# A change to a kernel

A Trainium2 kernel in raw Bass. Each change is traced through the code before it is run; then its result is given, and at the end why.

## The inputs

From the reference program:

~~~python
D_MODEL = 2048
BATCH = 1
SEQ = 256
DEPTH = 1
HEAD_DIM = 128
N_HEADS = D_MODEL // HEAD_DIM
H_A = N_HEADS // 2
H_B = N_HEADS - H_A
D_A = H_A * HEAD_DIM
D_B = H_B * HEAD_DIM
D_PROJ = 3 * D_A + 3 * D_B + H_B
DILATED_PATTERNS = ((128, 1), (512, 4), (2048, 16))
NUM_BUCKETS = 32
MAX_DISTANCE = 2048
FOX_BLOCK = 128
D_FF = ((8 * D_MODEL // 3 + 127) // 128) * 128
RMS_EPS = 1e-6
NEG_INF = -1e30
ATTN_SCALE = HEAD_DIM ** -0.5
kernel_name = "hybrid_dilated_fox_macaron"
_drawn_inputs = setup_inputs
def setup_inputs(seed: int = 0) -> dict:
    key = jax.random.key(seed)
    ks = jax.random.split(key, 17)
    f32 = jnp.float32
    def gain(k, shape):
        return (1.0 + 0.02 * jax.random.normal(k, shape)).astype(f32)
    x = jax.random.normal(ks[0], (BATCH, SEQ, D_MODEL), f32)
    ffn1_norm = gain(ks[1], (DEPTH, D_MODEL))
    ffn1_w_in = jax.random.normal(ks[2], (DEPTH, D_MODEL, 2 * D_FF), f32) * D_MODEL ** -0.5
    ffn1_w_out = jax.random.normal(ks[3], (DEPTH, D_FF, D_MODEL), f32) * D_FF ** -0.5
    mix_norm = gain(ks[4], (DEPTH, D_MODEL))
    w_in = jax.random.normal(ks[5], (DEPTH, D_MODEL, D_PROJ), f32) * D_MODEL ** -0.5
    q_norm_a = gain(ks[6], (DEPTH, HEAD_DIM))
    k_norm_a = gain(ks[7], (DEPTH, HEAD_DIM))
    q_norm_b = gain(ks[8], (DEPTH, HEAD_DIM))
    k_norm_b = gain(ks[9], (DEPTH, HEAD_DIM))
    forget_bias = (jnp.linspace(1.0, 4.0, H_B, dtype=f32)[None, :]
                   + 0.1 * jax.random.normal(ks[10], (DEPTH, H_B), f32))
    rel_bias_table = 0.5 * jax.random.normal(ks[11], (NUM_BUCKETS, H_A), f32)
    w_out = jax.random.normal(ks[12], (DEPTH, D_A + D_B, D_MODEL), f32) * (D_A + D_B) ** -0.5
    ffn2_norm = gain(ks[13], (DEPTH, D_MODEL))
    ffn2_w_in = jax.random.normal(ks[14], (DEPTH, D_MODEL, 2 * D_FF), f32) * D_MODEL ** -0.5
    ffn2_w_out = jax.random.normal(ks[15], (DEPTH, D_FF, D_MODEL), f32) * D_FF ** -0.5
    return {"x": x, "ffn1_norm": ffn1_norm, "ffn1_w_in": ffn1_w_in, "ffn1_w_out": ffn1_w_out,
            "mix_norm": mix_norm, "w_in": w_in, "q_norm_a": q_norm_a, "k_norm_a": k_norm_a,
            "q_norm_b": q_norm_b, "k_norm_b": k_norm_b, "forget_bias": forget_bias,
            "rel_bias_table": rel_bias_table, "w_out": w_out, "ffn2_norm": ffn2_norm,
            "ffn2_w_in": ffn2_w_in, "ffn2_w_out": ffn2_w_out}
def setup_inputs(seed=0):
    import zlib
    import numpy as np
    out = dict(_drawn_inputs(seed))
    spreads = {}
    factors = {'ffn1_norm': 6.069,
     'mix_norm': 6.224,
     'q_norm_a': 8.0,
     'k_norm_a': 8.0,
     'q_norm_b': 8.0,
     'k_norm_b': 8.0,
     'ffn2_norm': 7.337}
    for name, (base, spread) in spreads.items():
        noise = np.random.default_rng([zlib.crc32(name.encode()), seed]).standard_normal(out[name].shape)
        drawn = base * np.exp(spread * noise) if base else spread * noise
        out[name] = __import__('jax').numpy.asarray(drawn.astype(out[name].dtype))
    for name, factor in factors.items():
        out[name] = (out[name] * factor).astype(out[name].dtype)
    return out
~~~

## The kernel

This version passes the check below. Parts that the changes do not touch are left out, as marked.

~~~python
import math
from contextlib import ExitStack
import numpy as np
import concourse.bass as bass
from concourse import mybir
P = 128
D_MODEL, SEQ, HEAD_DIM = 2048, 256, 128
D_FF = ((8 * D_MODEL // 3 + 127) // 128) * 128
KT = D_MODEL // P
FT = D_FF // P
TB = SEQ // P
H_A = H_B = 8
# ... lines 13 to 18 left out
PATTERNS = ((128, 1), (512, 4), (2048, 16))
VEC = 384
W = 512
UNITS = -(-D_FF // W)
UNIT_W = [min(W, D_FF - W * j) for j in range(UNITS)]
IN_HALVES = KT // 2
N_OUT = D_MODEL // W
PASSES = 2
GROUPS = N_HEADS // 4
N_QKV = 3 * GROUPS
RAW_SLOTS, QKV_RAW_SLOTS, SLOTS, ACT_SLOTS = 6, 3, 4, 4
ACT_PAIRS = -(-FT // 2)
T1, B11, G0, T2, B21, T3, G1, B22, T4, U0 = 0, 2, 4, 6, 8, 10, 12, 14, 16, 18
UNIT_HALVES = 22
LOAD = {"B11": 0, "B12": 1, "B22": 2, "G0": 3, "B21": 4, "G1": 5, "U0": 6, "U1": 7}
IN, OUT = [0, 0], [0, 0]
IN_LEN = 2 * IN_HALVES + UNIT_HALVES * (UNITS - 1)
OUT[0] = IN[0] + IN_LEN
QKV = OUT[0] + PASSES * FT
WO = QKV + N_QKV * IN_HALVES
IN[1] = WO + N_OUT * IN_HALVES
OUT[1] = IN[1] + IN_LEN
END = OUT[1] + PASSES * FT
IN_P, OUT_P = [0, 0], [0, 0]
OUT_P[0] = 8 * UNITS
QKV_P = OUT_P[0] + PASSES * ACT_PAIRS
WO_P = QKV_P + N_QKV * 4
IN_P[1] = WO_P + N_OUT * 4
OUT_P[1] = IN_P[1] + 8 * UNITS
END_P = OUT_P[1] + PASSES * ACT_PAIRS
def unit_half(u, j):
    return IN[u] + (2 * IN_HALVES + UNIT_HALVES * (j - 1) if j else 0)
def raw_slot(n):
    for first, slots in ((OUT_P[1], RAW_SLOTS), (IN_P[1], RAW_SLOTS), (QKV_P, QKV_RAW_SLOTS), (OUT_P[0], RAW_SLOTS), (0, RAW_SLOTS)):
        if n >= first:
# ... lines 54 to 60 stand in the diff
def logit_slot(head):
    return IN_HALVES * (3 * (head // 4) + 2) + 6 + 2 * (head % 4)
def layer(nc, io, out):
    f32, f32r = mybir.dt.float32, mybir.dt.float32r
    ALU, ACT, AX = mybir.AluOpType, mybir.ActivationFunctionType, mybir.AxisListType
    ctx = ExitStack()
    with ctx:
# ... lines 68 to 73 left out
        x = sb("x", [P, TB, D_MODEL])
# ... lines 75 to 77 left out
        whi = sb("whi", [P, SLOTS, 2 * W], f32r)
        wlo = sb("wlo", [P, SLOTS, 2 * W], f32r)
        raw_at = place[0]
        raw = sb("raw", [P, RAW_SLOTS, 4 * W])
        tsum_at = place[0]
        tsum = sb("tsum", [P, 4 * W])
        gset = sb("gset", [P, 2, TB, W])
        p1s = sb("p1s", [P, W])
# ... lines 86 to 88 left out
        ident = sb("ident", [P, P])
# ... lines 90 to 111 left out
        aw_hi = sb("aw_hi", [P, ACT_SLOTS, 2, SEQ], f32r)
        aw_lo = sb("aw_lo", [P, ACT_SLOTS, 2, SEQ], f32r)
# ... lines 114 to 123 left out
        mult = sb("mult", [P, 3 * P])
# ... lines 125 to 139 left out
        bank = [ctx.enter_context(nc.psum_tensor(f"bank{i}", [P, W], f32)) for i in range(8)]
        acc = [bank[4:6], bank[6:8]]
        turn_bank, logit_bank, probT_bank, o_bank = bank[0:4]
        out_banks = [bank[4:6], bank[6:8], bank[0:2], bank[2:4]]
# ... lines 144 to 155 left out
        def sem(name):
            return ctx.enter_context(nc.semaphore(name))
        raw_full = [sem(f"raw_full{s}") for s in range(RAW_SLOTS)]
        def piece_half(n, i, n_el):
            return raw[:, raw_slot(n), i * n_el:(i + 1) * n_el]
# ... lines 161 to 163 left out
        def act_slot(u, c, p):
            return ((PASSES * u + c) * ACT_PAIRS + p) % ACT_SLOTS
        weights_hi, weights_lo, weights_used = sem("weights_hi"), sem("weights_lo"), sem("weights_used")
        x_loaded = [sem(f"x_loaded{c}") for c in range(N_OUT)]
        gains_loaded, gains2_loaded, f_loaded, vec_loaded, mixer_loaded, vec_stored, vec_copied = (
            sem(n) for n in ("gains_loaded", "gains2_loaded", "f_loaded", "vec_loaded", "mixer_loaded", "vec_stored", "vec_copied"))
        small_set, ident_zero, ident_ready, table_warm = (sem(n) for n in ("small_set", "ident_zero", "ident_ready", "table_warm"))
        gains_psum, gains_ready, gqk_ready, vec_psum, vec_ready, wf_hi_ready, wf_ready, fT_ready = (
            sem(n) for n in ("gains_psum", "gains_ready", "gqk_ready", "vec_psum", "vec_ready", "wf_hi_ready", "wf_ready", "fT_ready"))
        x_updated, x_psum, x_hi, x_ready = (sem(n) for n in ("x_updated", "x_psum", "x_hi", "x_ready"))
        ss_done, xss_ready, xms_ready, rstd_ready = (sem(n) for n in ("ss_done", "xss_ready", "xms_ready", "rstd_ready"))
        silu_done, act_f_done, act_psum, act_copied, aw_hi_ready, aw_ready = (
            sem(n) for n in ("silu_done", "act_f_done", "act_psum", "act_copied", "aw_hi_ready", "aw_ready"))
        xg_ready, s_summed, s_hi, s_ready = (sem(n) for n in ("xg_ready", "s_summed", "s_hi", "s_ready"))
        sums_done, copied, w_done, gate_added, c11_done = (
            sem(n) for n in ("sums_done", "copied", "w_done", "gate_added", "c11_done"))
        sq_done, hss_ready, hms_ready, hr_ready, hsc_ready, qn_ready, qk_psum, qkT_ready, v_ready = (
            sem(n) for n in ("sq_done", "hss_ready", "hms_ready", "hr_ready", "hsc_ready", "qn_ready", "qk_psum", "qkT_ready", "v_ready"))
        f_psum, f_copied, f_added, f_z_ready, f_m_ready, f_exped, f_logged, nlf_ready = (
            sem(n) for n in ("f_psum", "f_copied", "f_added", "f_z_ready", "f_m_ready", "f_exped", "f_logged", "nlf_ready"))
        ncum_psum, ncum_ready, row_psum, d_built = (sem(n) for n in ("ncum_psum", "ncum_ready", "row_psum", "d_built"))
        logit_psum, logit_ready, max_ready, nmax_ready, exp_ready, den_ready, rden_ready, prob_ready = (
# ... lines 186 to 192 stand in the diff
            def free(n):
                for u in range(2):
                    if IN_P[u] <= n < OUT_P[u]:
                        j, i = (n - IN_P[u]) // 8, (n - IN_P[u]) % 8
                        if j == 0:
                            return weights_lo, IN[u] + 2 * i + 2
                        if i == LOAD["B11"]:
                            return sums_done, 4 * ((UNITS - 1) * u + j)
                        last = {LOAD["B21"]: B21, LOAD["B12"]: T3, LOAD["B22"]: B22, LOAD["G0"]: G0, LOAD["G1"]: G1, LOAD["U0"]: U0, LOAD["U1"]: U0 + 2}[i]
                        return weights_lo, unit_half(u, j) + last + 2
                    end = (QKV_P, END_P)[u]
                    if OUT_P[u] <= n < end:
                        c, q = (n - OUT_P[u]) // ACT_PAIRS, (n - OUT_P[u]) % ACT_PAIRS
                        return weights_lo, OUT[u] + FT * c + min(2 * q + 2, FT)
                return weights_lo, QKV + 2 * (n - QKV_P) + 2
            def piece(n, src, tiles, w):
                slot = raw_slot(n)
                before = [m for m in range(n) if raw_slot(m) == slot]
                if before:
                    sem_free, value = free(before[-1])
                    sp.wait_ge(sem_free, value)
                sp.dma_start(raw[:, slot, 0:tiles * w].rearrange("p (k f) -> p k f", k=tiles), src).then_inc(raw_full[slot], 16)
            x_rows = io["x"][0].rearrange("(b p) d -> p b d", p=P)
            for u in range(2):
                w_in = io[f"ffn{u + 1}_w_in"][0].rearrange("(k p) f -> p k f", p=P)
                w_out = io[f"ffn{u + 1}_w_out"][0].rearrange("(t p) d -> p t d", p=P)
                for j in range(UNITS):
                    n, w = IN_P[u] + 8 * j, UNIT_W[j]
                    gate, up = slice(W * j, W * j + w), slice(D_FF + W * j, D_FF + W * j + w)
                    if j == 0:
                        for q in range(4):
                            if u == 0:
# ... lines 225 to 231 stand in the diff
                        piece(n + LOAD["B11"], w_in[:, 8:12, up], 4, w)
                        piece(n + LOAD["B12"], w_in[:, 8:12, gate], 4, w)
                        piece(n + LOAD["B22"], w_in[:, 12:16, gate], 4, w)
                        piece(n + LOAD["G0"], w_in[:, 0:4, gate], 4, w)
                        piece(n + LOAD["B21"], w_in[:, 12:16, up], 4, w)
                        piece(n + LOAD["G1"], w_in[:, 4:8, gate], 4, w)
                        piece(n + LOAD["U0"], w_in[:, 0:4, up], 4, w)
                        piece(n + LOAD["U1"], w_in[:, 4:8, up], 4, w)
                n = OUT_P[u]
                for c in range(PASSES):
                    for t in range(0, FT, 2):
                        tiles = min(2, FT - t)
                        piece(n, w_out[:, t:t + tiles, 2 * W * c:2 * W * (c + 1)], tiles, 2 * W)
                        n += 1
                if u == 0:
                    w_mix = io["w_in"][0].rearrange("(k p) f -> p k f", p=P)
                    for g in range(GROUPS):
                        for r in range(3):
                            col = (g // 2) * 3 * D_A + r * D_A + (g % 2) * W
                            for q in range(4):
                                piece(n, w_mix[:, 4 * q:4 * q + 4, col:col + W], 4, W)
                                n += 1
                    w_o = io["w_out"][0].rearrange("(k p) d -> p k d", p=P)
                    for c, i in WO_ORDER[0::2]:
                        piece(n, w_o[:, 2 * i:2 * i + 4, W * c:W * c + W], 4, W)
# ... lines 257 to 263 stand in the diff
        def _(pool):
            pool.memset(neg_half[:], -0.5).then_inc(small_set, 1)
            pool.memset(warm[:], 0.0).then_inc(small_set, 1)
            pool.memset(ident[:], 0.0).then_inc(ident_zero, 1)
            pool.wait_ge(ident_zero, 1)
            pool.affine_select(out=ident[:], in_=ident[:], compare_op=ALU.not_equal, fill=1.0, base=0,
                               pattern=[[-1, P]], channel_multiplier=1).then_inc(ident_ready, 1)
# ... lines 271 to 277 left out
            def x_power(s):
                pool.wait_ge(xms_ready, s + 1)
                pool.tensor_tensor(rstd[:, s, :], xms[:, s, :], neg_half[:, 0:TB], ALU.pow).then_inc(rstd_ready, 1)
# ... lines 281 to 286 left out
            pool.wait_ge(weights_lo, OUT[0])
            pool.dma_start(wf[:], io["w_in"][0].rearrange("(k p) f -> p k f", p=P)[:, :, 6 * D_A:6 * D_A + H_B]).then_inc(f_loaded, 16)
            pool.dma_start(f_bias[:], io["forget_bias"].to_broadcast([P, H_B])).then_inc(f_loaded, 16)
            pool.dma_start(mult[:], io["c_mult"]).then_inc(mixer_loaded, 16)
            pool.dma_start(causal[:], io["c_causal"]).then_inc(mixer_loaded, 16)
            pool.dma_start(upper[:], io["c_upper"]).then_inc(mixer_loaded, 16)
            pool.wait_ge(weights_lo, QKV)
            pool.wait_ge(vec_copied, 16)
            for b in range(TB):
# ... lines 296 to 299 left out
            for m in range(2 * GROUPS):
                pool.wait_ge(hms_ready, m + 1)
                pool.tensor_tensor(hr[:], hms[:], neg_half[:].rearrange("p (b i) -> p b i", b=TB), ALU.pow).then_inc(hr_ready, 1)
            x_power(2)
        @block.tensor
        def _(pe):
            mm = nc.tensor.matmul
            def half(h, banks, ks, w, stationary, k_total):
                pe.wait_ge(weights_lo, h + 1)
                slot = h % SLOTS
                for i, k in enumerate(ks):
                    hi, lo = whi[:, slot, i * w:(i + 1) * w], wlo[:, slot, i * w:(i + 1) * w]
                    for b in range(TB):
                        tok = slice(b * P, (b + 1) * P)
                        mm(banks[b][:, 0:w], stationary[:, k, 0, tok], hi, start=k == 0, stop=False, skip_group_check=True)
                        mm(banks[b][:, 0:w], stationary[:, k, 0, tok], lo, start=False, stop=False, skip_group_check=True)
# ... lines 316 to 321 stand in the diff
                else:
                    pe.wait_ge(x_loaded[n], 16)
                before = 16 * s + 4 * (n if s else n - 1)
                if before > 0:
                    pe.wait_ge(x_ready, before)
                banks = x_turn_banks(s, n)
                for i in range(4):
                    for b in range(TB):
                        last = nc.tensor.transpose(banks[i // 2][:, (i % 2) * SEQ + b * P:(i % 2) * SEQ + (b + 1) * P],
                                                   x[:, b, (4 * n + i) * P:(4 * n + i + 1) * P], ident[:])
                last.then_inc(x_psum, 1)
            def act_turn(u, j):
                pe.wait_ge(act_f_done, 2 * (UNITS * u + j + 1))
                if UNITS * u + j:
                    pe.wait_ge(act_copied, ACT_PAIRS * u + 2 * j)
                banks = act_turn_banks(j)
                for i in range(UNIT_W[j] // P):
                    for b in range(TB):
                        last = nc.tensor.transpose(banks[i // 2][:, (i % 2) * SEQ + b * P:(i % 2) * SEQ + (b + 1) * P],
                                                   gset[:, j % 2, b, i * P:(i + 1) * P], ident[:])
                last.then_inc(act_psum, 1)
            def small_products():
                pe.wait_ge(gains2_loaded, 6 * 16)
                rows = 2 * KT + 4
                nc.tensor.transpose(bank[6][:, 0:rows], gain_rows2[:], ident[0:rows, 0:rows]).then_inc(gains_psum, 1)
                pe.wait_ge(vec_loaded, 48)
                mm(bank[7][0:H_A, 0:VEC], table[:], one_hot[:], start=True, stop=True).then_inc(vec_psum, 1)
            def form(h, bank_out, stationary, w, start):
                for i in range(2):
                    pe.wait_ge(weights_lo, h + i + 1)
                    slot = (h + i) % SLOTS
                    for k in range(2):
                        hi, lo = whi[:, slot, k * w:(k + 1) * w], wlo[:, slot, k * w:(k + 1) * w]
                        st_hi, st_lo = stationary(2 * i + k, 0), stationary(2 * i + k, 1)
                        mm(bank_out[:, 0:w], st_hi, hi, start=start and i == 0 and k == 0, stop=False, skip_group_check=True)
                        mm(bank_out[:, 0:w], st_hi, lo, start=False, stop=False, skip_group_check=True)
                        last = mm(bank_out[:, 0:w], st_lo, hi, start=False, stop=i == 1 and k == 1, skip_group_check=True)
                    last.then_inc(weights_used, 1)
            def plain(h, k, banks, starts, w, last_k):
                pe.wait_ge(weights_lo, h + 1)
                slot = h % SLOTS
                for i in range(2):
                    hi, lo = whi[:, slot, i * w:(i + 1) * w], wlo[:, slot, i * w:(i + 1) * w]
                    for b in range(TB):
                        tok = slice(b * P, (b + 1) * P)
                        mm(banks[b][:, 0:w], xs[:, k + i, 0, tok], hi, start=starts[b] and k + i == 0, stop=False, skip_group_check=True)
                        mm(banks[b][:, 0:w], xs[:, k + i, 0, tok], lo, start=False, stop=False, skip_group_check=True)
                        last = mm(banks[b][:, 0:w], xs[:, k + i, 1, tok], hi, start=False, stop=k + i == last_k, skip_group_check=True)
                last.then_inc(weights_used, 1)
            def plain_unit(u):
                Y, V, Z, X = unit_banks(0)
# ... lines 373 to 384 left out
            def unit(u, j):
                Y, V, Z, X = unit_banks(j)
# ... lines 387 to 408 left out
                form(base + B22, Z, lambda k, t: sf[:, 3, k, t, :], w, False)
                pe.wait_ge(w_done, first + 1)
                form(base + T4, Y, lambda k, t: xs[:, 12 + k, t, blk1], w, False)
                for i in range(4):
                    plain(base + U0 + i, 2 * i, (V, Y), (False, False), w, 7)
            def ffn_out(u):
# ... lines 415 to 421 stand in the diff
                        pe.wait_ge(weights_lo, h + 1)
                        for b in range(TB):
                            tok = slice(b * P, (b + 1) * P)
                            st_hi, st_lo = aw_hi[:, a, k % 2, tok], aw_lo[:, a, k % 2, tok]
                            for i in range(2):
                                hi, lo = whi[:, slot, i * W:(i + 1) * W], wlo[:, slot, i * W:(i + 1) * W]
                                mm(banks[i][b][:], st_hi, hi, start=k == 0, stop=False, skip_group_check=True)
                                mm(banks[i][b][:], st_hi, lo, start=False, stop=False, skip_group_check=True)
                                last = mm(banks[i][b][:], st_lo, hi, start=False, stop=k == FT - 1, skip_group_check=True)
                        last.then_inc(weights_used, 1)
                        if c == 0 and k == 3:
# ... lines 433 to 438 stand in the diff
                    pe.wait_ge(qkT_ready, 2 * m + r)
                for i in range(2):
                    for b in range(TB):
                        last = nc.tensor.transpose(turn_bank[:, i * SEQ + b * P:i * SEQ + (b + 1) * P],
                                                   qn[:, b, (2 * r + i) * P:(2 * r + i + 1) * P], ident[:])
                last.then_inc(qk_psum, 1)
            def forget_product():
                pe.wait_ge(wf_ready, 1)
                pe.wait_ge(x_ready, 32)
                for k in range(KT):
                    mm(o_bank[0:2 * H_B, 0:SEQ], wfs[:, k].rearrange("p a h -> p (a h)"), xs[:, k, 0, :], start=k == 0, stop=False,
                       skip_group_check=True)
                    last = mm(o_bank[0:H_B, 0:SEQ], wfs[:, k, 0, :], xs[:, k, 1, :], start=False, stop=k == KT - 1,
                              skip_group_check=True)
                last.then_inc(f_psum, 1)
            def forget_turn():
                pe.wait_ge(fT_ready, 1)
                for b in range(TB):
                    last = nc.tensor.transpose(o_bank[:, b * 2 * H_B:(b + 1) * 2 * H_B], fT[:, b * P:(b + 1) * P],
                                               ident[0:2 * H_B, 0:2 * H_B])
                last.then_inc(f_psum, 1)
            def forget_sums():
                pe.wait_ge(nlf_ready, 1)
                pe.wait_ge(mixer_loaded, 5 * 16)
                mm(o_bank[:, 0:H_B], upper[:, 0, 0:P], nlf[:, 0, :], start=True, stop=True, skip_group_check=True)
                mm(o_bank[:, H_B:2 * H_B], upper[:, 0, P:SEQ], nlf[:, 0, :], start=True, stop=False, skip_group_check=True)
                mm(o_bank[:, H_B:2 * H_B], upper[:, 1, P:SEQ], nlf[:, 1, :], start=False, stop=True,
                   skip_group_check=True).then_inc(ncum_psum, 1)
            def forget_rows(pair):
                for h in (2 * pair, 2 * pair + 1):
                    bank = (logit_bank, probT_bank)[h % 2]
                    if h > 1:
                        pe.wait_ge(d_built, h - 1)
                    mm(bank[:, 0:SEQ], nlf[:, 0, h:h + 1].to_broadcast([P, P]), upper[:, 0, :], start=True, stop=False,
                       skip_group_check=True)
                    mm(bank[:, P:SEQ], nlf[:, 1, h:h + 1].to_broadcast([P, P]), upper[:, 1, P:SEQ], start=False, stop=True,
                       skip_group_check=True).then_inc(row_psum, 1)
            def logits(head):
# ... lines 477 to 483 left out
                mm(logit_bank[:, P:3 * P], qT[:, i, P:2 * P], kT[:, i, :], start=True, stop=True,
                   skip_group_check=True).then_inc(logit_psum, 1)
            def prob_turn(head):
# ... lines 487 to 489 left out
                for c in range(3):
                    last = nc.tensor.transpose(probT_bank[:, c * P:(c + 1) * P], pnorm[:, head % 2, c * P:(c + 1) * P], ident[:])
                last.then_inc(probT_psum, 1)
            def weighted(head):
# ... lines 494 to 500 left out
                mm(o_bank[:, P:SEQ], vN[:, 1, col:col + P], pT[:, SEQ:3 * P], start=False, stop=True,
                   skip_group_check=True).then_inc(o_psum, 1)
# ... lines 503 to 527 left out
            def qkv():
                for t in range(IN_HALVES * N_QKV):
# ... lines 530 to 532 left out
                    half(QKV + t, acc[c % 2], (2 * hh, 2 * hh + 1), W, xs, KT)
                    between(t)
            def out_projection():
                for p, (n, i) in enumerate(WO_ORDER):
                    if n > 1 and i == 0:
                        pe.wait_ge(x_updated, 8 + 2 * (n - 1))
                    pe.wait_ge(mix_ready, 2 * i + 2)
                    half(WO + p, acc[n % 2], (2 * i, 2 * i + 1), W, mix, N_HEADS)
                    between(QKV - QKV + IN_HALVES * N_QKV + p)
# ... lines 542 to 551 stand in the diff
            ffn_out(0)
            qkv()
            out_projection()
            plain_unit(1)
            for j in range(1, UNITS):
                unit(1, j)
            ffn_out(1)
        @block.scalar
        def _(act_e):
            A = nc.scalar.activation
            def loaded(n):
                act_e.wait_ge(raw_full[raw_slot(n)], RAW_FULL[n])
            def split(h, src, n_el):
                if h >= SLOTS:
                    act_e.wait_ge(weights_used, h - SLOTS + 1)
                A(whi[:, h % SLOTS, 0:n_el], src, ACT.Copy).then_inc(weights_hi, 1)
            def mixer_split(t):
# ... lines 569 to 578 stand in the diff
            def x_squares(s, n):
                if s:
                    act_e.wait_ge(x_updated, 8 * (s - 1) + 2 * (n + 1))
                else:
                    act_e.wait_ge(x_loaded[n], 16)
                for b in range(TB):
                    if s or n:
                        act_e.wait_ge(ss_done, 8 * s + 2 * n + b - 1)
                    A(junk[:, b, :], x[:, b, n * W:(n + 1) * W], ACT.Square, accum_out=ss4[:, s, b, n:n + 1]).then_inc(ss_done, 1)
            def silu(u, j):
                Y, V, Z, X = unit_banks(j)
                w, s = UNIT_W[j], j % 2
                act_e.wait_ge(rstd_ready, 2 * u + 1)
                if j == 0:
                    act_e.wait_ge(weights_used, IN[u] + IN_HALVES)
                else:
                    act_e.wait_ge(gate_added, 2 * ((UNITS - 1) * u + j))
                for b in range(TB):
                    src = (Z, X)[b][:, 0:w] if j == 0 else gset[:, s, b, 0:w]
                    A(gset[:, s, b, 0:w], src, ACT.Silu, scale=rstd[:, 2 * u, b:b + 1]).then_inc(silu_done, 1)
            def act_copy(u, j):
# ... lines 600 to 602 left out
                tiles, banks = UNIT_W[j] // P, act_turn_banks(j)
                for i in range(0, tiles, 2):
                    n = min(2, tiles - i)
                    A(act[:, 4 * j + i:4 * j + i + n, :], banks[i // 2][:, 0:n * SEQ].rearrange("p (k s) -> p k s", k=n),
                      ACT.Copy).then_inc(act_copied, 1)
            def act_window_hi(u, c, p):
                tiles = min(2, FT - 2 * p)
                act_e.wait_ge(act_copied, ACT_PAIRS * u + p + 1)
                if p >= ACT_SLOTS:
                    act_e.wait_ge(weights_used, OUT[u] + FT * c + 2 * (p - ACT_SLOTS) + 2)
                elif c:
                    act_e.wait_ge(weights_used, OUT[u] + min(2 * (ACT_PAIRS - ACT_SLOTS + p) + 2, FT))
                else:
# ... lines 616 to 622 stand in the diff
                else:
                    act_e.dma_start(out[0, b * P:(b + 1) * P, n * W:(n + 1) * W], x[:, b, n * W:(n + 1) * W]).then_inc(stored, 16)
            def plain_unit(u):
# ... lines 626 to 647 stand in the diff
                first, w2 = (UNITS - 1) * u + j - 1, 2 * w
                act_e.wait_ge(sums_done, 4 * first + 1)
                for i in range(2):
                    split(base + T1 + i, tsum[:, i * w2:(i + 1) * w2], w2)
                loaded(n + LOAD["B11"])
                for i in range(2):
                    split(base + B11 + i, piece_half(n + LOAD["B11"], i, w2), w2)
                loaded(n + LOAD["G0"])
# ... lines 656 to 665 left out
                loaded(n + LOAD["B21"])
# ... lines 667 to 734 left out
            def exps(head):
                act_e.wait_ge(nmax_ready, head + 1)
                q = head % 2
                for b in range(TB):
                    c = slice(b * P, b * P + (b + 1) * P)
                    last = A(prob[:, q, c], prob[:, q, c], ACT.Exp, bias=nmx[:, q, b:b + 1],
# ... lines 741 to 800 left out
            for p in range(len(WO_ORDER)):
                mixer_split(IN_HALVES * N_QKV + p)
                mixer(IN_HALVES * N_QKV + p)
                for c in range(3):
                    if p == WO_DONE[c] + 7:
                        x_split_hi(2, c)
                    if p == WO_DONE[c] + 8:
                        x_squares(2, c)
# ... lines 809 to 813 left out
            store(3, 1)
        @block.vector
        def _(dve):
            V = nc.vector
            def split(h, src, n_el):
                dve.wait_ge(weights_hi, h + 1)
                V.tensor_tensor(wlo[:, h % SLOTS, 0:n_el], src, whi[:, h % SLOTS, 0:n_el].bitcast(f32),
# ... lines 821 to 829 stand in the diff
                                           gains[:, 16 * s + k:16 * s + k + 1], xs[:, k, 0, :].bitcast(f32),
                                           ALU.mult, ALU.subtract).then_inc(x_ready, 1)
            def form_inputs(u):
                dve.wait_ge(x_ready, 16 * (2 * u + 1))
                V.tensor_tensor(xg[:], xs[:, KT // 2:KT, 0, :].bitcast(f32), xs[:, KT // 2:KT, 1, :].bitcast(f32),
                                ALU.add).then_inc(xg_ready, 1)
            def form_sums(u):
                dve.wait_ge(xg_ready, u + 1)
                A11, A21, A12, A22 = xg[:, 0:4, 0:P], xg[:, 0:4, P:2 * P], xg[:, 4:8, 0:P], xg[:, 4:8, P:2 * P]
                V.tensor_tensor(A22, A21, A22, ALU.add).then_inc(s_summed, 1)
# ... lines 840 to 848 left out
            def x_stats(s):
                dve.wait_ge(ss_done, 8 * (s + 1))
                V.reduce_sum(xss[:, s, :], ss4[:, s, :, :], AX.X).then_inc(xss_ready, 1)
                dve.wait_ge(xss_ready, s + 1)
                V.tensor_scalar(xms[:, s, :], xss[:, s, :], 1.0 / D_MODEL, EPS, ALU.mult, ALU.add).then_inc(xms_ready, 1)
            def x_update(done, banks, n, factor):
                dve.wait_ge(weights_used, done)
                for b in range(TB):
                    V.scalar_tensor_tensor(x[:, b, n * W:(n + 1) * W], banks[b][:], factor, x[:, b, n * W:(n + 1) * W],
                                           ALU.mult, ALU.add).then_inc(x_updated, 1)
            def swiglu(u, j):
                Y, V_, Z, X = unit_banks(j)
                U, w, s = UNITS * u + j, UNIT_W[j], j % 2
                dve.wait_ge(weights_used, unit_half(u, j + 1) if j + 1 < UNITS else OUT[u])
                dve.wait_ge(rstd_ready, 2 * u + 1)
                dve.wait_ge(silu_done, 2 * U + 2)
                V.scalar_tensor_tensor(gset[:, s, 1, 0:w], Y[:, 0:w], rstd[:, 2 * u, 1:2], gset[:, s, 1, 0:w],
                                       ALU.mult, ALU.mult).then_inc(act_f_done, 1)
                if j:
                    V.tensor_tensor(p1s[:, 0:w], V_[:, 0:w], p1s[:, 0:w], ALU.add).then_inc(c11_done, 1)
                    dve.wait_ge(c11_done, (UNITS - 1) * u + j)
                up0 = p1s if j else V_
                V.scalar_tensor_tensor(gset[:, s, 0, 0:w], up0[:, 0:w], rstd[:, 2 * u, 0:1], gset[:, s, 0, 0:w],
                                       ALU.mult, ALU.mult).then_inc(act_f_done, 1)
            def act_window_lo(u, c, p):
                tiles, a = min(2, FT - 2 * p), act_slot(u, c, p)
                dve.wait_ge(aw_hi_ready, ACT_PAIRS * (PASSES * u + c) + p + 1)
                V.tensor_tensor(aw_lo[:, a, 0:tiles, :], act[:, 2 * p:2 * p + tiles, :], aw_hi[:, a, 0:tiles, :].bitcast(f32),
                                ALU.subtract).then_inc(aw_ready, 1)
            def small_values():
                dve.wait_ge(gains_psum, 2)
                V.tensor_copy(gains[:, KT:3 * KT + 4], bank[6][:, 0:2 * KT + 4]).then_inc(gains_ready, 1)
                dve.wait_ge(gains_ready, 2)
                for g in range(2):
                    q = 3 * KT + 2 * g
                    V.scalar_tensor_tensor(gqk[:, g:g + 1], gains[:, q:q + 1], SCALE, gains[:, q + 1:q + 2],
                                           ALU.mult, ALU.mult).then_inc(gqk_ready, 1)
                dve.wait_ge(vec_psum, 1)
                V.tensor_tensor(vec[:], bank[7][0:H_A, 0:VEC], vec_mask[:], ALU.add).then_inc(vec_ready, 1)
            def full(n):
                dve.wait_ge(raw_full[raw_slot(n)], RAW_FULL[n])
            def whole(n, w):
                return raw[:, raw_slot(n), 0:4 * w]
            def sum_t1(u, j):
# ... lines 893 to 895 left out
                if j > 1:
                    dve.wait_ge(weights_lo, unit_half(u, j - 1) + T4 + 2)
# ... lines 898 to 905 left out
            def sum_t2(u, j):
                n, w = IN_P[u] + 8 * j, UNIT_W[j]
                dve.wait_ge(sums_done, 4 * ((UNITS - 1) * u + j - 1) + 2)
                dve.wait_ge(weights_lo, unit_half(u, j) + B11 + 2)
                V.tensor_tensor(whole(n + LOAD["B11"], w), whole(n + LOAD["B12"], w), whole(n + LOAD["B11"], w),
                                ALU.add).then_inc(sums_done, 1)
            def sum_t4(u, j):
                n, w = IN_P[u] + 8 * j, UNIT_W[j]
                dve.wait_ge(sums_done, 4 * ((UNITS - 1) * u + j - 1) + 3)
                V.tensor_tensor(tsum[:, 0:4 * w], whole(n + LOAD["B21"], w), whole(n + LOAD["B11"], w),
                                ALU.subtract).then_inc(sums_done, 1)
# ... lines 917 to 931 stand in the diff
                        form_splits(u)
                    if u == 0 and i == 14:
                        small_values()
                sum_t1(u, 1)
                sum_t3(u, 1)
            def unit(u, j):
                Y, V_, Z, X = unit_banks(j)
# ... lines 939 to 959 left out
                V.tensor_tensor(gset[:, s, 1, 0:w], Y[:, 0:w], gset[:, s, 1, 0:w], ALU.add).then_inc(w_done, 1)
# ... lines 961 to 965 left out
                V.tensor_tensor(gset[:, s, 1, 0:w], X[:, 0:w], gset[:, s, 1, 0:w], ALU.add).then_inc(gate_added, 1)
# ... lines 967 to 970 left out
                V.tensor_tensor(gset[:, s, 0, 0:w], Z[:, 0:w], gset[:, s, 0, 0:w], ALU.add).then_inc(gate_added, 1)
# ... lines 972 to 994 left out
            def head_sums(m):
# ... lines 996 to 998 left out
                V.tensor_scalar(hms[:], hss[:], 1.0 / HEAD_DIM, EPS, ALU.mult, ALU.add).then_inc(hms_ready, 1)
            def head_norm(m):
                c = 3 * (m // 2) + m % 2
                dve.wait_ge(hr_ready, m + 1)
                V.tensor_tensor(hsc[:], hr[:], rstd[:, 1, :].rearrange("p (b a) -> p b a", a=1).to_broadcast([P, TB, 4]),
                                ALU.mult).then_inc(hsc_ready, 1)
# ... lines 1005 to 1022 left out
            def forget_tiles(pair):
# ... lines 1024 to 1028 left out
                for h in (2 * pair, 2 * pair + 1):
                    dve.wait_ge(row_psum, h + 1)
                    for b in range(TB):
                        lo, hi = b * P, b * P + (b + 1) * P
                        last = V.scalar_tensor_tensor(dmat[:, H_A + h, lo:hi], (logit_bank, probT_bank)[h % 2][:, 0:(b + 1) * P],
                                                      ncum[:, b, h:h + 1], causal[:, lo:hi], ALU.subtract, ALU.add)
                    last.then_inc(d_built, 1)
            def softmax_max(head):
# ... lines 1037 to 1042 left out
                for b in range(TB):
                    last = V.reduce_max(mx[:, q, b:b + 1], prob[:, q, b * P:b * P + (b + 1) * P], AX.X)
                last.then_inc(max_ready, 1)
                dve.wait_ge(max_ready, head + 1)
                V.tensor_scalar(nmx[:, q, :], mx[:, q, :], -1.0, None, ALU.mult).then_inc(nmax_ready, 1)
            def softmax_norm(head):
                q = head % 2
                dve.wait_ge(exp_ready, head + 1)
                if head < H_A:
                    for b in range(TB):
                        c = slice(b * P, b * P + (b + 1) * P)
                        last = V.scalar_tensor_tensor(prob[:, q, c], prob[:, q, c], 1.0, mult[:, c], ALU.mult, ALU.mult,
                                                      accum_out=den[:, q, b:b + 1])
                    last.then_inc(den_ready, 1)
# ... lines 1057 to 1061 left out
                for b in range(TB):
                    c = slice(b * P, b * P + (b + 1) * P)
                    last = V.tensor_scalar(pnorm[:, q, c], prob[:, q, c], rden[:, q, b:b + 1], None, ALU.mult)
                last.then_inc(prob_ready, 1)
# ... lines 1066 to 1068 left out
            def mixer(t):
# ... lines 1070 to 1087 left out
                if t == 14:
                    dve.wait_ge(f_logged, 1)
                    V.tensor_tensor(nlf[:], f_e[:], f_r[:], ALU.add).then_inc(nlf_ready, 1)
# ... lines 1091 to 1101 left out
            V.tensor_copy(gains[:, 0:KT], bank[0][:, 0:KT]).then_inc(gains_ready, 1)
# ... lines 1103 to 1110 left out
            for p in range(len(WO_ORDER)):
                mixer_split(IN_HALVES * N_QKV + p)
                mixer(IN_HALVES * N_QKV + p)
                for c in range(3):
                    if p == WO_DONE[c] + 4:
                        x_update(WO + WO_DONE[c] + 1, acc[c % 2], c, 1.0)
                    if p == WO_DONE[c] + 7:
                        x_split_lo(2, c)
            plain_unit(1)
# ... lines 1120 to 1127 stand in the diff
    large = exact + (np.log(np.maximum(d, np.float32(1)) / np.float32(exact)) / np.float32(math.log(MAX_DISTANCE / exact))
                     * np.float32(NUM_BUCKETS - exact)).astype(np.int32)
    return np.where(np.arange(SEQ) < exact, np.arange(SEQ), np.minimum(large, NUM_BUCKETS - 1))
def constants():
    dist = np.arange(SEQ)
    count = sum(((dist % d == 0) & (dist <= w)).astype(np.float32) for w, d in PATTERNS)
    one_hot = np.zeros((NUM_BUCKETS, VEC), np.float32)
    vec_mask = np.full((H_A, VEC), MASKED, np.float32)
    for d, bucket in enumerate(buckets()):
        if count[d]:
# ... lines 1138 to 1141 left out
    c_mult = np.where(delta >= 0, count[np.maximum(delta, 0)], 0).astype(np.float32)
    c_causal = np.where(delta >= 0, 0, MASKED).astype(np.float32)
    j = np.arange(TB)[None, :, None] * P + np.arange(P)[:, None, None]
    c_upper = (j <= np.arange(SEQ)[None, None, :]).astype(np.float32)
    return {"c_one_hot": one_hot, "c_vec_mask": vec_mask, "c_mult": c_mult, "c_causal": c_causal, "c_upper": c_upper}
def kernel(**inputs):
# ... lines 1148 to 1151 left out
    io = {name: nc.dram_tensor(name, a.shape, mybir.dt.from_np(a.dtype), kind="ExternalInput").ap() for name, a in arrays.items()}
# ... lines 1153 to 1156 left out
~~~

## The check

Each version is built for the chip and then run in the instruction-level simulator with its race detector on. The run must end, and the outputs must be finite and agree with the reference within bounds. A version can fail by a data race, a semaphore race, a deadlock, NaN or inf, wrong values, a read of memory that it has not written, or a refusal by the build. The simulator fills memory that was never written with NaN and refuses most reads of bytes that still belong to an earlier tile.

## Change 1, to the kernel above

~~~diff
--- before.py
+++ after.py
@@ -54,7 +54,7 @@
             return (n - first) % slots
 RAW_FULL = {}
 for _n in range(END_P):
-    RAW_FULL[_n] = 16 * (1 + sum(1 for _m in range(_n) if raw_slot(_m) == raw_slot(_n)))
+    RAW_FULL[_n] = 16 * (1 + (raw_slot(_n) == raw_slot(0)) + sum(1 for _m in range(_n) if raw_slot(_m) == raw_slot(_n)))
 WO_ORDER = ([(0, i) for i in range(6)] + [(1, i) for i in range(6)] + [(0, 6), (0, 7), (1, 6), (1, 7)]
             + [(n, i) for n in (2, 3) for i in range(IN_HALVES)])
 WO_DONE = [13, 15, 23, 31]
@@ -186,7 +186,7 @@
             sem(n) for n in ("logit_psum", "logit_ready", "max_ready", "nmax_ready", "exp_ready", "den_ready", "rden_ready", "prob_ready"))
         probT_psum, probT_ready, o_psum, mix_hi, mix_ready = (
             sem(n) for n in ("probT_psum", "probT_ready", "o_psum", "mix_hi", "mix_ready"))
-        stored = sem("stored")
+        stored, bank_done = sem("stored"), sem("bank_done")
         block = ctx.enter_context(nc.Block())
         @block.sync
         def _(sp):
@@ -225,7 +225,12 @@
                                 sp.dma_start(x[:, :, q * W:(q + 1) * W], x_rows[:, :, q * W:(q + 1) * W]).then_inc(x_loaded[q], 16)
                             elif q == 3:
                                 sp.wait_ge(logit_ready, N_HEADS)
-                            piece(n + q, w_in[:, 4 * q:4 * q + 4, gate], 4, w)
+                            if u == 0 and q == 0:
+                                for i in range(2):
+                                    sp.dma_start(raw[:, 0, 2 * i * w:2 * (i + 1) * w].rearrange("p (k f) -> p k f", k=2),
+                                                 w_in[:, 2 * i:2 * i + 2, gate]).then_inc(raw_full[0], 16)
+                            else:
+                                piece(n + q, w_in[:, 4 * q:4 * q + 4, gate], 4, w)
                         for q in range(4):
                             piece(n + 4 + q, w_in[:, 4 * q:4 * q + 4, up], 4, w)
                     else:
@@ -257,7 +262,7 @@
                         n += 1
             assert n == END_P
             for c in (2, 3):
-                sp.wait_ge(x_updated, 8 * 2 + 2 * c + 1)
+                sp.wait_ge(x_updated, 8 * 2 + 4 + c - 1)
                 sp.dma_start(out[0, 0:P, c * W:(c + 1) * W], x[:, 0, c * W:(c + 1) * W]).then_inc(stored, 16)
             sp.wait_ge(stored, 6 * 16)
         @block.gpsimd
@@ -316,6 +321,9 @@
                         last = mm(banks[b][:, 0:w], stationary[:, k, 1, tok], hi, start=False, stop=k == k_total - 1,
                                   skip_group_check=True)
                 last.then_inc(weights_used, 1)
+            def wake(count):
+                for i in range(count):
+                    nc.tensor.transpose(bank[1][:, (i % 4) * P:(i % 4 + 1) * P], ident[:], ident[:])
             def x_turn(s, n):
                 if s:
                     pe.wait_ge(x_updated, 8 * (s - 1) + 2 * (n + 1))
@@ -415,7 +423,8 @@
                 for c in range(PASSES):
                     banks = out_banks[2 * c:2 * c + 2]
                     pe.wait_ge(act_copied, ACT_PAIRS * u + (2 * UNITS if c else 2 * (UNITS - 1)))
-                    for k in range(FT):
+                    ends = FT - 3 if u == 1 and c == 1 else FT
+                    for k in range(ends):
                         h = OUT[u] + FT * c + k
                         slot, a = h % SLOTS, act_slot(u, c, k // 2)
                         pe.wait_ge(aw_ready, ACT_PAIRS * (PASSES * u + c) + k // 2 + 1)
@@ -433,6 +442,21 @@
                             act_turn(u, UNITS - 1)
                         if c == 1 and u == 0 and k in (4, 8):
                             x_turn(1, k // 4 - 1)
+                    if ends < FT:
+                        pe.wait_ge(aw_ready, 2 * PASSES * ACT_PAIRS)
+                    for b in range(TB if ends < FT else 0):
+                        tok = slice(b * P, (b + 1) * P)
+                        for i in range(2):
+                            for k in range(ends, FT):
+                                h = OUT[u] + FT * c + k
+                                slot, a = h % SLOTS, act_slot(u, c, k // 2)
+                                pe.wait_ge(weights_lo, h + 1)
+                                st_hi, st_lo = aw_hi[:, a, k % 2, tok], aw_lo[:, a, k % 2, tok]
+                                hi, lo = whi[:, slot, i * W:(i + 1) * W], wlo[:, slot, i * W:(i + 1) * W]
+                                mm(banks[i][b][:], st_hi, hi, start=False, stop=False, skip_group_check=True)
+                                mm(banks[i][b][:], st_hi, lo, start=False, stop=False, skip_group_check=True)
+                                last = mm(banks[i][b][:], st_lo, hi, start=False, stop=k == FT - 1, skip_group_check=True)
+                            last.then_inc(bank_done, 1)
             def qk_turn(m, r):
                 pe.wait_ge(qn_ready, 2 * (m + 1))
                 if m or r:
@@ -542,10 +566,13 @@
                     for c in range(3):
                         if p == WO_DONE[c] + 3:
                             x_turn(2, c)
+            pe.wait_ge(ident_ready, 1)
+            wake(8)
             pe.wait_ge(gains_loaded, 16)
-            pe.wait_ge(ident_ready, 1)
             nc.tensor.transpose(bank[0][:, 0:KT], gain_rows[:], ident[0:KT, 0:KT]).then_inc(gains_psum, 1)
+            wake(4)
             x_turn(0, 0)
+            wake(16)
             plain_unit(0)
             for j in range(1, UNITS):
                 unit(0, j)
@@ -569,10 +596,10 @@
                 n = QKV_P + t // 2
                 loaded(n)
                 split(QKV + t, piece_half(n, t % 2, 2 * W), 2 * W)
-            def x_split_hi(s, n):
+            def x_split_hi(s, n, part=range(4)):
                 act_e.wait_ge(x_psum, 4 * s + n + 1)
                 banks = x_turn_banks(s, n)
-                for i in range(4):
+                for i in part:
                     k = 4 * n + i
                     A(xs[:, k, 0, :], banks[i // 2][:, (i % 2) * SEQ:(i % 2 + 1) * SEQ], ACT.Copy,
                       scale=gains[:, 16 * s + k:16 * s + k + 1]).then_inc(x_hi, 1)
@@ -616,7 +643,7 @@
                     act_e.wait_ge(weights_used, unit_half(u, UNITS - 1) + B22 + 2)
                 A(aw_hi[:, act_slot(u, c, p), 0:tiles, :], act[:, 2 * p:2 * p + tiles, :], ACT.Copy).then_inc(aw_hi_ready, 1)
             def store(n, b=None):
-                act_e.wait_ge(x_updated, 8 * 2 + 2 * n + (2 if b is None else b + 1))
+                act_e.wait_ge(x_updated, 8 * 2 + (2 * n + 2 if b is None else 4 + 2 * b + n - 1))
                 if b is None:
                     act_e.dma_start(out[0].rearrange("(b p) d -> p b d", p=P)[:, :, n * W:(n + 1) * W],
                                     x[:, :, n * W:(n + 1) * W]).then_inc(stored, 16)
@@ -626,22 +653,29 @@
                 w2 = 2 * UNIT_W[0]
                 for i in range(2 * IN_HALVES):
                     n = IN_P[u] + i // 2
-                    if u == 0 and i in (0, 2, 3, 4):
-                        x_split_hi(0, max(0, i - 1))
-                    loaded(n)
+                    if u == 0 and i == 0:
+                        x_split_hi(0, 0, (0, 1))
+                    if u == 0 and 2 <= i < 8:
+                        x_split_hi(0, i // 2, (0, 1) if i % 2 == 0 else (2, 3))
+                    if u == 0 and i == 0:
+                        act_e.wait_ge(raw_full[0], 16)
+                    else:
+                        loaded(n)
                     split(IN[u] + i, piece_half(n, i % 2, w2), w2)
-                    if u == 0 and i >= 7 and i < 11:
-                        x_squares(0, i - 7)
+                    if u == 0 and i == 0:
+                        x_split_hi(0, 0, (2, 3))
+                    if u == 0 and i >= 8 and i < 12:
+                        x_squares(0, i - 8)
                     if u == 1 and i == 6:
                         x_squares(2, 3)
                     if u == 1 and i == 7:
                         x_split_hi(2, 3)
-                    if i == 12:
-                        silu(u, 0)
                     if i == 13:
                         for f in range(4):
                             act_e.wait_ge(s_summed, 4 * u + (1, 3, 3, 4)[f])
                             A(sf[:, f, :, 0, :], s_sum(f), ACT.Copy).then_inc(s_hi, 1)
+                    if i == 14:
+                        silu(u, 0)
             def unit(u, j):
                 Y, V, Z, X = unit_banks(j)
                 base, n, w, s = unit_half(u, j), IN_P[u] + 8 * j, UNIT_W[j], j % 2
@@ -821,9 +855,9 @@
                                 ALU.subtract).then_inc(weights_lo, 1)
             def mixer_split(t):
                 split(QKV + t, piece_half(QKV_P + t // 2, t % 2, 2 * W), 2 * W)
-            def x_split_lo(s, n):
+            def x_split_lo(s, n, part=range(4)):
                 banks = x_turn_banks(s, n)
-                for i in range(4):
+                for i in part:
                     k = 4 * n + i
                     dve.wait_ge(x_hi, 16 * s + 4 * n + 2 * (i // 2) + 2)
                     V.scalar_tensor_tensor(xs[:, k, 1, :], banks[i // 2][:, (i % 2) * SEQ:(i % 2 + 1) * SEQ],
@@ -917,15 +951,20 @@
             def plain_unit(u):
                 w2 = 2 * UNIT_W[0]
                 for i in range(2 * IN_HALVES):
-                    if u == 0 and i in (0, 2, 3, 4):
-                        x_split_lo(0, max(0, i - 1))
+                    if u == 0 and i == 0:
+                        x_split_lo(0, 0, (0, 1))
+                    if u == 0 and 2 <= i < 8:
+                        x_split_lo(0, i // 2, (0, 1) if i % 2 == 0 else (2, 3))
                     split(IN[u] + i, piece_half(IN_P[u] + i // 2, i % 2, w2), w2)
+                    if u == 0 and i == 0:
+                        x_split_lo(0, 0, (2, 3))
                     if u == 1 and i == 3:
                         x_update(IN[1], acc[1], 3, 1.0)
                     if u == 1 and i == 7:
                         x_split_lo(2, 3)
+                    if i == 12:
+                        x_stats(2 * u)
                     if i == 11:
-                        x_stats(2 * u)
                         form_inputs(u)
                         form_sums(u)
                     if i == 13:
@@ -1120,8 +1159,11 @@
             for j in range(1, UNITS):
                 unit(1, j)
             ffn_out(1)
-            x_update(END, out_banks[2], 2, 0.5)
-            x_update(END, out_banks[3], 3, 0.5)
+            for b in range(TB):
+                for n in (2, 3):
+                    dve.wait_ge(bank_done, 2 * b + n - 1)
+                    V.scalar_tensor_tensor(x[:, b, n * W:(n + 1) * W], out_banks[n][b][:], 0.5, x[:, b, n * W:(n + 1) * W],
+                                           ALU.mult, ALU.add).then_inc(x_updated, 1)
 def buckets():
     d = np.arange(SEQ, dtype=np.float32)
     exact = NUM_BUCKETS // 2
~~~

### Trace

1. Hunks in order.
- `RAW_FULL`: entries of slot 0 grow by 16; `raw_full[0]` only.
- New semaphore `bank_done`.
- SP: piece 0 becomes two DMAs into `raw[:, 0, ...]`, each `.then_inc(raw_full[0], 16)`.
- SP final waits on `x_updated` renumbered.
- PE: `wake` transposes `ident` into `bank[1]`.
- PE `ffn_out`: the last three tiles of u=1, c=1 are reordered by bank, with `bank_done` in place of `weights_used`.
- PE prologue: `ident_ready` wait first, then wakes 8, 4 and 16.
- ACT: `x_split_hi` takes `part`; `store` counts renumbered; `plain_unit` moves splits, squares and `silu`, and half 0 waits `raw_full[0]` at 16.
- DVE: `x_split_lo` takes `part`; `x_stats` moves to i=12; the final update goes by bank on `bank_done`.

2. Constants. 8*2048//3 = 5461, so D_FF = 5504, FT = 43, UNITS = 11, last width 384, ACT_PAIRS = 22. The width of unit 0 is 512, so `w2` = 1024.

3. Bytes of the split load. i=0 writes `raw[:, 0, 0:1024]` from k 0 and 1; i=1 writes 1024:2048 from k 2 and 3. `piece_half(0, 0, 1024)` is 0:1024 and `piece_half(0, 1, 1024)` is 1024:2048. Shapes are [P, 2, 512] on both sides. The data lands where each half reads it.

4. Counts of slot 0. `RAW_FULL[0]` = 16*(1+1+0) = 32. Piece 6 takes slot 0 next: 16*(1+1+1) = 48, which equals two DMAs plus its own. Later slot-0 pieces keep the extra 16; other slots keep their numbers. Piece 6 first waits `free(0)` = (weights_lo, 2). DVE half 1 follows ACT half 1, which waits 32 through `loaded(0)`, so piece 6 cannot be in flight with the first two. Totals agree.

5. Intermediate value: which increments meet `act_e.wait_ge(raw_full[0], 16)`? SP issues the i=0 DMA and then at once the i=1 DMA. No wait stands between them, both raise `raw_full[0]`, and their 32 units come from separate engine completions. The Trainium skill's DMA page states that completion is not FIFO per issuing engine, and that with two DMAs in flight on one semaphore, an early wait can be filled by the later DMA's completions while part of the first has not landed. Concretely, 15 units from i=0 and 1 from i=1 make 16. ACT then runs `A(whi[:, 0, 0:1024], raw[:, 0, 0:1024])` over bytes still being written. Sharing a queue is no substitute for the wait.

6. Does something else order ACT behind the first DMA? Before half 0, ACT does `x_split_hi(0, 0, (0, 1))`, which waits `x_psum` 1, hence `x_loaded[0]`. That is the x load, issued by SP before both weight DMAs; it says nothing about them. The next line is the wait at 16. DVE `split(0)` waits only `weights_hi` 1, so it inherits the same weak wait. Nothing printed closes this. The fault stands.

7. Is this the style elsewhere? `gains2_loaded` at 96, `mixer_loaded` at 80 and `vec_loaded` at 48 appear to be multi-DMA totals, though some of their issues are in left-out lines. `x_loaded` has one semaphore per chunk. None of the printed ones is an evident partial wait with a second DMA in flight.

8. Tail of `ffn_out`. ends = 40 for u=1, c=1. Slots of h for k=40..42 are three different ones of four. The last split, h=END-1, waits `weights_used` END-4; the k loop leaves the count at END-3. The window p=21 waits OUT+43+36, below OUT+43+40. `aw_ready` is awaited at 88 = 4*22, its total. Pairs 20 and 21 sit in aw slots (66+20)%4 = 2 and 3. No deadlock here.

9. `bank_done`: PE order b0i0, b0i1, b1i0, b1i1 gives 1 to 4. DVE waits 2b+n-1: 1, 2, 3, 4 for (0,2), (0,3), (1,2), (1,3). The banks are 0, 2, 1, 3; PE has moved to another bank whenever DVE reads one. The increment is on the last matmul of that bank, and matmuls complete in order. Each bank gets all 43 tiles, with `start=k == 0` in the earlier loop and `stop` at k=42.

10. `x_updated`: 8+8+4 = 20 before the tail, then 21 (b0,n2), 22 (b0,n3), 23 (b1,n2), 24 (b1,n3). SP waits 16+4+c-1 = 21 and 22. `store(n, 1)` waits 16+4+2+n-1 = 23 and 24; the whole stores wait 18 and 20 for n=0 and 1. These agree.

11. `wake` writes fp32 transposes of `ident` into `bank[1]` after `ident_ready`. The gains transpose uses `bank[0]`. Could wake(16) overwrite x_turn(0, 0) before ACT reads it? `x_turn_banks` is in left-out lines, so this stays open. Later PE matmuls in bank 1 follow in order.

12. Split parts. ACT produces `x_hi` 2, weights 0, `x_hi` 4; DVE waits `x_hi` 2, `weights_hi` 1, `x_hi` 4. At i=2..7 both sides take n = 1, 1, 2, 2, 3, 3 in the same halves. ACT split 6 needs `weights_used` 3 and split 7 needs 4, both available before chunk 3 is needed by gate halves 6 and 7. PE's exact waits in `plain_unit` are left out.

13. Statistics. ACT squares at i=8..11 bring `ss_done` to 8; DVE `x_stats` at i=12 waits 8, Pool raises `rstd_ready`, and `silu` at i=14 waits for it. The `s_summed` wait at ACT i=13 is served by DVE i=11. No cycle shows. Whether PE could refill Z and X before the later `silu` rests on unseen lines.

14. Weighing: the partial wait at 16 is fixed by printed lines and comes at the very first weight half. It would be reported as a semaphore race, with a data race on `raw[:, 0, 0:1024]` as its consequence. The open items in steps 11 and 13 are weaker. The forecast is a semaphore race on `raw_full[0]`. The remaining doubt is whether the detector takes two DMAs of one queue as ordered.

Verdict before the run: it fails with a semaphore race (chance of passing: 14 in 100).

### Result

The version failed with a semaphore race.

~~~text
SemaphoreRace: Activation (I-10288) waits for semaphore $100 raw_full0 >= 16, which can be met by SP (I-111) (incremented it to 16) and also by SP (I-112) (incremented it to 32): on hardware the wait may pass after either.
~~~

## Trying a fix

Step 5 found it: the Activation wait for `raw_full0 >= 16` can be met by SP I-111, the first half, or I-112, the second, because both raise one semaphore with no order between them. The first half needs its own semaphore; `RAW_FULL` then loses the extra 16. No other printed place has the slip.

~~~diff
--- before.py
+++ after.py
@@ -55,5 +55,5 @@
 RAW_FULL = {}
 for _n in range(END_P):
-    RAW_FULL[_n] = 16 * (1 + (raw_slot(_n) == raw_slot(0)) + sum(1 for _m in range(_n) if raw_slot(_m) == raw_slot(_n)))
+    RAW_FULL[_n] = 16 * (1 + sum(1 for _m in range(_n) if raw_slot(_m) == raw_slot(_n)))
 WO_ORDER = ([(0, i) for i in range(6)] + [(1, i) for i in range(6)] + [(0, 6), (0, 7), (1, 6), (1, 7)]
             + [(n, i) for n in (2, 3) for i in range(IN_HALVES)])
@@ -187,5 +187,5 @@
         probT_psum, probT_ready, o_psum, mix_hi, mix_ready = (
             sem(n) for n in ("probT_psum", "probT_ready", "o_psum", "mix_hi", "mix_ready"))
-        stored, bank_done = sem("stored"), sem("bank_done")
+        stored, bank_done, first_half = sem("stored"), sem("bank_done"), sem("first_half")
         block = ctx.enter_context(nc.Block())
         @block.sync
@@ -229,5 +229,5 @@
                                 for i in range(2):
                                     sp.dma_start(raw[:, 0, 2 * i * w:2 * (i + 1) * w].rearrange("p (k f) -> p k f", k=2),
-                                                 w_in[:, 2 * i:2 * i + 2, gate]).then_inc(raw_full[0], 16)
+                                                 w_in[:, 2 * i:2 * i + 2, gate]).then_inc((first_half, raw_full[0])[i], 16)
                             else:
                                 piece(n + q, w_in[:, 4 * q:4 * q + 4, gate], 4, w)
@@ -659,5 +659,5 @@
                         x_split_hi(0, i // 2, (0, 1) if i % 2 == 0 else (2, 3))
                     if u == 0 and i == 0:
-                        act_e.wait_ge(raw_full[0], 16)
+                        act_e.wait_ge(first_half, 16)
                     else:
                         loaded(n)
~~~

Half 0 waits for `first_half` at 16, which only its own DMA raises. Half 1 waits for `raw_full[0]` at 16 through `loaded(0)`, and piece 6 raises it to 32 only after `weights_lo` 2, so every slot count agrees again. The patch costs one more semaphore. The doubt left is a hidden second fault: the `wake` writes to `bank[1]`, or the moved splits and `silu` against left-out waits of the tensor engine. Chance of passing: 83 in 100.

The patched version passed the check.

The run confirms the patch as a whole in the simulator; the patched version was not run on a chip. It cures the fault: each wait now needs the full increment of the DMA whose bytes are read. The two-DMA load and the early start on half 0 stay, at the price of one semaphore, and no order is added between the DMAs. The wakes, the moved splits and the bank-wise tail passed with it, but no run tested one of them alone.

## Why change 1 failed

Two unordered DMAs raise `raw_full[0]` by 16 each, and a wait for only 16 of those 32 identifies neither of them; only the wait for the whole 32 covers both. The rule comes from the message; the Trainium skill's DMA page gives the hardware reason, that engines finish independently, and reports stale partitions on trn2 in one test program with two in-flight DMAs sharing a semaphore. A chip would be exposed too; this kernel on a chip: not run. The kernel before the change loaded piece 0 with one DMA and waited for its whole 16.

The trace in hindsight. The forecast before the run was right. Step 5 decided it, and step 6 ruled out `x_loaded[0]` as a cover. The counts in steps 4, 8, 9 and 10 recount correctly. The data race that step 14 adds is not in the message.

Steps 11, 12 and 13 leaned on left-out lines (`x_turn_banks`, the PE side of `plain_unit`), and so did step 7 in part. The patched version keeps the wakes, the split parts, the later `silu` and the bank-wise tail, and it passes. That settles these doubts for the simulator only.

To carry over. When one DMA is split in two so that a consumer can start on the first part, check that every increment which the early wait does not count is ordered after that wait or after the increments that it counts. A semaphore of its own for the first DMA is one way to get this; a count equal to the first increment does not identify that DMA when both are in flight on one semaphore.
